# A change to a kernel

A Trainium2 kernel in raw Bass. Each change is traced through the code before it is run; then its result is given, and at the end why.

## The inputs

From the reference program:

~~~python
D_MODEL = 1024
BATCH = 1
SEQ = 512
DEPTH = 2
N_MIXERS = 2
EPS = 1e-6
ATTN_HEADS = 16
ATTN_KV_HEADS = 4
ATTN_HEAD_DIM = D_MODEL // ATTN_HEADS
ATTN_GROUP = ATTN_HEADS // ATTN_KV_HEADS
WINDOW = 128
BLOCK = 128
ROPE_THETA = 500000.0
ROPE_DIM = ATTN_HEAD_DIM // 4
Q_W = ATTN_HEADS * ATTN_HEAD_DIM
KV_W = ATTN_KV_HEADS * ATTN_HEAD_DIM
MEM_LEN = 256
MEM_HEADS = 4
MEM_HEAD_DIM = 128
MEM_W = MEM_HEADS * MEM_HEAD_DIM
LRU_WIDTH = D_MODEL
LRU_BLOCKS = 8
LRU_BLOCK_DIM = LRU_WIDTH // LRU_BLOCKS
LRU_C = 8.0
CONV_WIDTH = 4
CONV_LEFT = (CONV_WIDTH - 1) // 2
ATTN_IN_W = Q_W + 2 * KV_W + MEM_W
LRU_IN_W = 2 * LRU_WIDTH + MEM_W
MIX_OUT_W = Q_W + MEM_W
D_FF = 4 * D_MODEL
NEG = -1e30
GRID_W = 64
WIN_H_MAX = 8
WIN_W = 16
COL_BLOCK = 16
COL_SLAB = 32
NA_HEADS = 8
NA_HEAD_DIM = 64
NA_WIDTH = NA_HEADS * NA_HEAD_DIM
GLA_HEADS = 4
GLA_DK = 64
GLA_DV = 128
GLA_QK_WIDTH = GLA_HEADS * GLA_DK
GLA_V_WIDTH = GLA_HEADS * GLA_DV
GLA_GATE_RANK = 16
GLA_TAU = 16.0
def setup_inputs(seed=0):
    out = dict(first_inputs(seed))
    for name, value in second_inputs(seed + 1).items():
        if name != "x":
            out[name + "_2"] = value
    return out
def setup_inputs(seed=0):
    import zlib
    import numpy as np
    out = dict(_drawn_inputs(seed))
    spreads = {}
    factors = {'mem_norm': 7.019,
     'attn_sinks': 8.0,
     'lru_ba': 36.867,
     'lru_bx': 8.0,
     'ffn1_norm_2': 4.528,
     'na_rpb_2': 3.245,
     'na_gain_2': 16.299,
     'gla_gain_2': 27.004,
     'ffn2_norm_2': 6.389,
     'b_gate_f_2': 2.939,
     'b_gate_b_2': 2.746}
    for name, (base, spread) in spreads.items():
        noise = np.random.default_rng([zlib.crc32(name.encode()), seed]).standard_normal(out[name].shape)
        drawn = base * np.exp(spread * noise) if base else spread * noise
        out[name] = __import__('jax').numpy.asarray(drawn.astype(out[name].dtype))
    for name, factor in factors.items():
        out[name] = (out[name] * factor).astype(out[name].dtype)
    return out
~~~

## The kernel

This version passes the check below. Parts that the changes do not touch are left out, as marked.

~~~python
import math
import numpy as np
import concourse.bass as bass
from concourse import mybir
F32 = mybir.dt.float32
F32R = mybir.dt.float32r
I32 = mybir.dt.int32
U8 = mybir.dt.uint8
ALU = mybir.AluOpType
ACT = mybir.ActivationFunctionType
AX_X = mybir.AxisListType.X
P = 128
D = 1024
DT = D // P
S = 512
SB = S // P
# ... lines 17 to 25 left out
CB = 16
# ... lines 27 to 29 left out
GLA_HEADS, GLA_DK, GLA_DV = 4, 64, 128
GLA_TAU = 16.0
NEG = -1e30
SLAB_T = 16
# ... lines 34 to 48 left out
    def __init__(self, name, kind, slabs, tiles, blocks, layer=None, group=None, norm=None, next_norm=None, src=None,
                 alpha=None, last=False, ntile=None):
        self.name, self.kind, self.slabs, self.tiles, self.blocks = name, kind, slabs, tiles, blocks
        self.ktiles = tiles // blocks
        self.layer, self.group, self.src, self.alpha, self.ntile = layer, group, src, alpha, ntile
        self.norm = norm
        self.next_norm = next_norm
        self.last = last
def plan():
# ... lines 58 to 64 left out
        ph.append(Phase(f"in1_{l}", "proj", ntile // 2, 16, 2, norm=norm, layer=l, ntile=ntile))
# ... lines 66 to 74 left out
    for l in range(DEPTH):
        for f in range(2):
# ... lines 77 to 81 left out
            if f == 0:
                ph.append(Phase(f"in2_{l}", "proj", 12, 16, 2, norm=norm, layer=2 + l, ntile=24))
                ph.append(Phase(f"out2_{l}", "resid", 4, 16, 2, src="mix", alpha=1.0, last=True, next_norm=norm + 1,
                                layer=2 + l))
                norm += 1
    at = dict(slab=0, hid=0, swi=0)
    for p in ph:
        p.at = dict(at)
        at["slab"] += p.slabs
        if p.kind == "relu2":
            at["hid"] += p.slabs * p.blocks
        if p.kind == "swiglu":
            at["hid"] += p.slabs
            at["swi"] += p.slabs
# ... lines 96 to 100 left out
MID = 4
def gained(n):
    return n - (n > MID)
STEPS = [256, 128] + LEVELS
NSTEP = len(STEPS)
# ... lines 106 to 112 stand in the diff
    if H == 128:
        return [((2 * d + m) * P, (2 * m + d) * P, (2 * m + 1 - d) * P, P) for d in range(2) for m in range(2)]
    return [(m * 256, (m + 2 * d) * P, (2 - 2 * d) * P, 256) for m in range(2)]
def program(nc, a, out):
    def sem(name):
        return nc.alloc_semaphore(name)
    base = 16512
    KB = 1024
# ... lines 121 to 127 left out
    w_hi = at("w_hi", [2, SLAB_T * P], F32R, o_spl)
    w_lo = at("w_lo", [2, SLAB_T * P], F32R, o_spl + 16 * KB)
# ... lines 130 to 137 left out
    proj = at("proj", [24, S], F32, o_big)
# ... lines 139 to 146 left out
    mixG_hi = at("mixG_hi", [4, S], F32R, o_big + 64 * KB)
    mixG_lo = at("mixG_lo", [4, S], F32R, o_big + 72 * KB)
# ... lines 149 to 174 left out
    vtok_g = at("vtok_g", [SB, GLA_HEADS * GLA_DV], F32, o_big + 32 * KB)
    gy = at("gy", [2, 2, S], F32, o_big + 48 * KB)
    gl = at("gl", [2, 2, S], F32, o_big + 56 * KB)
    gfin = at("gfin", [2, 2, S], F32, o_big)
# ... lines 179 to 195 left out
    ones = const("ones", [P])
# ... lines 197 to 200 left out
    tmp = const("tmp", [2, S])
# ... lines 202 to 215 left out
    eps_c = const("eps_c", [1])
# ... lines 217 to 220 left out
    def v(name, i=0, n=1):
        return vec[:, VEC[name] + i:VEC[name] + i + n]
    mem_rms = tmp[:, 0, 0:MEM]
    ps = nc.alloc_psum_tensor("ps", [P, 8, BANK], F32)
# ... lines 225 to 232 left out
    mm_done = sem("mm_done")
# ... lines 234 to 258 left out
    esink_done = sem("esink_done")
# ... lines 260 to 263 left out
    rec_done = sem("rec_done")
# ... lines 265 to 298 left out
    fac_ready = sem("fac_ready")
    a_psum = sem("a_psum")
    a_read = sem("a_read")
    go_psum = sem("go_psum")
    gsq_done = sem("gsq_done")
# ... lines 304 to 309 stand in the diff
    cv0 = sem("cv0")
    xch = sem("xch")
    xc_ready = sem("xc_ready")
    g_mm = sem("g_mm")
    te_done = sem("te_done")
# ... lines 315 to 332 left out
    g_step = sem("g_step")
    gy_ready = sem("gy_ready")
    out_st = sem("out_st")
    Q = 4
    EV0 = 2 * Q
    def wait_all_dense(eng, slab):
        eng.wait_ge(evac, EV0 + Q * slab)
    class Unit:
        pass
    def window_units():
        us = []
# ... lines 344 to 363 left out
    def memory_units(l):
        us = []
# ... lines 366 to 380 left out
    def near_units(l):
        us = []
# ... lines 383 to 405 left out
    SECTIONS = {"window": window_units(), "mem0": memory_units(0), "mem1": memory_units(1),
                "near0": near_units(0), "near1": near_units(1)}
    un = fin = 0
    for name, us in SECTIONS.items():
# ... lines 410 to 457 left out
    def _(pool):
# ... lines 459 to 463 left out
        def squares(n, wait):
            if n:
                pool.wait_ge(ss_mm, n)
            wait(0)
            pool.tensor_tensor(ssq[:], x[:, 0, :], x[:, 0, :], ALU.mult).then_inc(ssq_ready, 1)
            with pool.Fori(1, DT) as m:
                wait(m)
                pool.wait_ge(ssq_ready, m + DT * n)
                pool.wait_ge(const_in, 16)
                pool.tensor_tensor(sq[:], tile(m), tile(m), ALU.mult).then_inc(sq_done, 1)
                pool.wait_ge(sq_done, m + (DT - 1) * n)
                pool.tensor_tensor(ssq[:], ssq[:], sq[:], ALU.add).then_inc(ssq_ready, 1)
# ... lines 476 to 493 left out
        def near(p, l):
            us = SECTIONS[f"near{l}"]
            wait_all_dense(pool, p.at["slab"] + p.slabs)
# ... lines 497 to 506 left out
            for j in range(NCB):
                off = NA_OFF[j] + 16
                var = {0: 0, -16: 2}.get(NA_OFF[j], 1)
                if j >= 2:
                    pool.wait_ge(s_read, us[2 * j - 3].n + 1)
# ... lines 512 to 532 left out
        def exponents(l):
            pool.wait_ge(gs_done, l + 1)
            pool.wait_ge(o_psum, SECTIONS[f"near{l}"][-1].n + 1)
            for s, H in enumerate(STEPS):
# ... lines 537 to 539 left out
                for part in range(2):
                    for f in range(2):
                        to = dec[:, s % 2, part, f, :].rearrange("p (n u h) -> p n u h", u=2, h=H)
                        for u in range(2):
                            d = 1 - (part + u) % 2
                            sums = gsum[:, d, f, :]
                            half = sums.rearrange("p (n u h) -> p n u h", u=2, h=H)[:, :, u, :]
                            m = H - 1 + d
                            mid = sums.rearrange("p (n h) -> p n h", h=2 * H)[:, :, m:m + 1].to_broadcast([P, nb, H])
                            last = pool.tensor_tensor(to[:, :, u, :], (half, mid)[1 - u], (mid, half)[1 - u],
                                                      ALU.subtract)
                last.then_inc(diff_done, 1)
        for p in PHASES:
            if p.kind == "gates":
                gelu_arguments(p)
            if p.kind == "proj" and p.layer >= 2:
                near(p, p.layer - 2)
                exponents(p.layer - 2)
            if p.name == "up2_0_0_0":
                squares(MID + 1, lambda m: pool.wait_ge(x_new, m + 1))
            if p.name in ("up2_0_0_0", "up2_1_0_0"):
                load_tables(p, int(p.name[4]))
            if p.kind == "resid" and p.last:
                e = Q // p.blocks
                squares(p.next_norm, lambda m: pool.wait_ge(evac, e * m + (EV0 + Q * p.at["slab"] + e)))
    TERMS = ((0, 0), (0, 1), (1, 0))
    @blk.tensor
    def _(pe):
        def token_rms(n):
            pe.wait_ge(ssq_ready, DT * (n + 1))
# ... lines 570 to 595 stand in the diff
            wait_all_dense(pe, p.at["slab"] - 1)
            for q in range(2):
                pe.wait_ge(lo_done, p.at["slab"] + q + 1)
                for m in range(2):
                    for k in range(4):
                        for n, (wp, xp) in enumerate(TERMS):
                            kk = 4 * q + k
                            last = pe.matmul(ps[:, 4 + m, :], (mem_hi, mem_lo)[xp][:, kk, m * P:(m + 1) * P],
                                             (w_hi, w_lo)[wp][:, q, k * BANK:(k + 1) * BANK],
                                             start=(kk == 0 and n == 0), stop=(kk == 7 and n == 2))
                last.then_inc(mm_done, Q)
        def attention(us):
            def scores(u):
                if u is not us[0]:
                    pe.wait_ge(s_read, u.n)
                for i in range(4):
                    o = score_ps(u, i)
                    if u.kind == "near":
                        o = o.rearrange("p (r c) -> p r c", c=SLAB_C)
                    last = pe.matmul(o, u.q[i], u.k[i], start=True, stop=True)
                last.then_inc(s_ready, 1)
            def turn_probs(u):
                pe.wait_ge(exp_done, u.n + 1)
                if u is not us[0]:
# ... lines 620 to 625 left out
            def weigh(u):
                pe.wait_ge(pt_ready, u.n + 1)
                if u is not us[0]:
# ... lines 629 to 634 left out
            def turn_out(u):
                if u.kind == "near":
                    pe.wait_ge(on_ready, u.nf + 1)
                else:
                    pe.wait_ge(o_ready, u.n + 1)
                if u.f > us[0].f:
                    pe.wait_ge(ot_ready, u.f)
                for t in range(u.ntile):
# ... lines 643 to 653 stand in the diff
            turn_out(us[-1])
            pe.wait_ge(ot_ready, us[-1].f + 1)
        def turn_values(groups, n0):
            for n, group in enumerate(groups):
                if n >= 2:
                    pe.wait_ge(vt_ready, n0 + n - 1)
                for t, src in enumerate(group):
                    last = pe.transpose(ps[:, 4 + n % 2, t * P:(t + 1) * P], src, ident[:])
                last.then_inc(vt_psum, 1)
            pe.wait_ge(vt_ready, n0 + len(groups))
        def window_prep():
            pe.wait_ge(win_in, 48)
            for t in range(10):
                if t >= 2:
                    pe.wait_ge(rope_t, t - 1)
                pe.matmul(ps[:, t % 2, :], rope_swap[:], proj[:, t, :], start=True, stop=True).then_inc(rope_mm, 1)
            turn_values([[proj[:, 10 + i % 2, (2 * n + i // 2) * P:(2 * n + i // 2 + 1) * P] for i in range(4)]
                         for n in range(2)], NVT["window"])
            pe.wait_ge(rope_done, 10)
        def lru_gates(p):
            for n in range(DT):
# ... lines 675 to 677 left out
                pe.wait_ge(evac, EV0 + Q * p.at["slab"] + n)
# ... lines 679 to 683 left out
                last.then_inc(mm_done, 1)
# ... lines 685 to 691 left out
        def gla_prep(l):
# ... lines 693 to 700 left out
            for b in range(SB):
                for h in range(4):
                    last = pe.transpose(ps[:, b, h * P:(h + 1) * P], proj[:, 16 + h, b * P:(b + 1) * P], ident[:])
            last.then_inc(vt_psum, 1)
        def gla(l):
            pe.wait_ge(gprep, l + 1)
            for hd in range(GLA_HEADS):
                f, lo = hd // 2, GLA_DK * (hd % 2)
                for b in range(SB):
                    last = pe.matmul(ps[:, hd, b * P:(b + 1) * P], proj[lo:lo + GLA_DK, 14 + f, b * P:(b + 1) * P],
                                     proj[lo:lo + GLA_DK, 12 + f, b * P:(b + 1) * P], start=True, stop=True)
            last.then_inc(a_psum, 1)
            for j, (s, d) in enumerate(PRODUCTS):
# ... lines 714 to 718 left out
                for hd in range(GLA_HEADS):
                    lo = GLA_DK * (hd % 2)
                    queries, keys = (fac[lo:lo + GLA_DK, s % 2, part, hd // 2, :] for part in range(2))
                    for c0, s0, t0, w in level_products(STEPS[s], d):
                        last = pe.matmul(ps[:, 4 * (j % 2) + hd, c0:c0 + w], keys[:, s0:s0 + P],
# ... lines 724 to 741 stand in the diff
            last = pe.matmul(ps[:, 7, 0:MEM], ones[:], mem_sq[:, k, :], start=(k == 0), stop=(k == DT - 1))
        last.then_inc(mem_ss, 1)
        pe.wait_ge(const_in, 48)
        for p in PHASES:
            s1 = p.at["slab"] + p.slabs
            if p.kind == "memk":
                product(p, lambda k: (mem_hi[:, k, :], mem_lo[:, k, :]), mem_ready, 0, MEM)
            elif p.kind == "memv":
                memory_values(p)
            elif p.kind == "proj":
                if p.layer == 0:
                    pe.wait_ge(mem_rt, 1)
                product(p, lambda k: (xg_hi[:, k, :], xg_lo[:, k, :]), xg_ready, DT * gained(p.norm), rms=p.norm)
                if p.layer >= 2:
                    codes(p.layer - 2)
                wait_all_dense(pe, s1)
                if p.layer == 0:
                    window_prep()
                    attention(SECTIONS["window"])
                    attention(SECTIONS["mem0"])
                elif p.layer == 1:
                    pe.wait_ge(ss_rt, p.norm + 1)
                    attention(SECTIONS["mem1"])
                else:
                    l = p.layer - 2
# ... lines 767 to 774 left out
            elif p.kind == "resid" and p.src == "mix":
                if p.layer == 0:
                    src = lambda k: (mixA_hi[:, k, :], mixA_lo[:, k, :])
                elif p.layer == 1:
                    pe.wait_ge(y_ready, DT)
# ... lines 780 to 789 stand in the diff
                if p.name == "up2_0_0_0":
                    token_rms(MID)
                product(p, lambda k: (xg_hi[:, k, :], xg_lo[:, k, :]), xg_ready, DT * gained(p.norm),
                        rms=p.norm if p.group == 0 else None)
        token_rms(NORMS - 1)
    @blk.scalar
    def _(act):
        def split_high(s, q, w, i=0, stride=0):
            act.wait_ge(slab_in[q], 16 * (s // 2 + 1) + 8 * stride * i)
            if not (isinstance(i, int) and s < 2):
                act.wait_ge(mm_done, Q * (s - 1) + Q * stride * i)
            act.activation(w_hi[:, q, 0:w], w_raw[:, q, 0:w], ACT.Copy).then_inc(hi_done, 1)
        def pick(t, j):
            return t[:, bass.ds(j, 1), :].rearrange("p a s -> p (a s)")
        def each_slab(p, epilogue):
            s0, n2 = p.at["slab"], p.slabs // 2
# ... lines 806 to 811 left out
            if p.next_tiles:
                with act.Fori(0, n2) as i:
# ... lines 814 to 818 left out
        def epilogue(p):
            s0 = p.at["slab"]
            def relu2(i, q):
                for b in range(2):
# ... lines 823 to 825 left out
                    act.activation(pick(hid_hi, j), tmp[:, b, :], ACT.Copy).then_inc(hid_h, 1)
            def swiglu(i, q):
                j = 2 * i + q
                act.wait_ge(evac, 2 * Q * i + (EV0 + Q * (s0 + q) + 2))
                act.activation(tmp[:, 0, :], tmp[:, 0, :], ACT.Silu).then_inc(silu_done, 1)
                act.wait_ge(hval, j + (p.at["hid"] + 1))
                act.wait_ge(const_in, 48)
                act.activation(pick(hid_hi, j), tmp[:, 1, :], ACT.Copy).then_inc(hid_h, 1)
            def resid(i, q):
                if not p.last or p.next_norm in (MID, NORMS - 1):
                    return
                for b in range(p.blocks):
                    m = 2 * p.blocks * i + (p.blocks * q + b)
                    act.wait_ge(evac, 2 * Q * i + (EV0 + Q * (s0 + q) + Q // p.blocks * (b + 1)))
                    act.wait_ge(const_in, 48)
                    g = vec[:, bass.ds(m + (VEC["norm"] + DT * p.next_norm), 1)]
                    act.activation(pick(xg_hi, m), pick(x, m), ACT.Copy, scale=g).then_inc(xg_h, 1)
            return {"relu2": relu2, "swiglu": swiglu, "resid": resid}.get(p.kind, lambda i, q: None)
        def rms(n):
# ... lines 845 to 853 stand in the diff
                last.then_inc(exp_done, 1)
# ... lines 855 to 860 stand in the diff
                act.activation(turned(u), ps[:, 4:4 + u.nk, :], ACT.Copy).then_inc(pt_ready, 1)
                if u.kind == "near" and u.last:
                    act.wait_ge(o_ready, u.n + 1)
                    if u.nf:
                        act.wait_ge(nvar_done, u.nf)
                    act.activation(sq[:], tmp[:, u.f % 2, :], ACT.Square, accum_out=nss[:]).then_inc(nss_done, 1)
        def values(dsts, n0):
            for n, dst in enumerate(dsts):
                act.wait_ge(vt_psum, n0 + n + 1)
                act.activation(dst, ps[:, 4 + n % 2, :], ACT.Copy).then_inc(vt_ready, 1)
        def lru(p, w):
            lam = lam_s
            def first_tap(n):
                if n >= 3:
                    act.wait_ge(y_done, n - 2)
                act.activation(xc[:, n % 3, :], proj[:, n, :], ACT.Identity, bias=v("conv_b", n),
                               scale=v("conv_w", 4 * n + 1)).then_inc(cv0, 1)
            def high(n):
                act.wait_ge(conv_done, n + 1)
                if n >= 2:
                    act.wait_ge(mm_done, Q * p.at["slab"] + n - 1)
                act.activation(xc_hi[:, n % 2, :], xc[:, n % 3, :], ACT.Copy).then_inc(xch, 1)
            def gates(n):
# ... lines 884 to 886 left out
                act.wait_ge(mm_done, Q * p.at["slab"] + n + 1)
# ... lines 888 to 891 left out
                act.wait_ge(evac, EV0 + Q * p.at["slab"] + n + 1)
# ... lines 893 to 905 left out
            def root(n):
                act.wait_ge(sqrt_in, n + 1)
                act.activation(l_w[:], l_w[:], ACT.Sqrt).then_inc(sqrt_done, 1)
# ... lines 909 to 915 left out
            for n in range(DT):
# ... lines 917 to 920 left out
                if n + 2 < DT:
                    high(n + 2)
                act.wait_ge(y_done, n + 1)
                act.activation(mixL_hi[:, n, :], l_y[:, n % 2, :], ACT.Copy).then_inc(y_hi, 1)
                if n + 1 < DT:
                    root(n + 1)
                if n % 4 == 3:
                    split_high(p.at["slab"] + n // 4 + 2, n // 4, w)
        def gla_prep(p, l):
# ... lines 930 to 934 left out
            act.activation(gl[:], gl[:], ACT.Ln, bias=1.0).then_inc(gl_done, 1)
            wait_all_dense(act, p.at["slab"] + p.slabs)
            act.wait_ge(vt_psum, NVT[f"gla{l}"] + 1)
            act.activation(vtok_g[:], ps[:, 0:4, :], ACT.Copy).then_inc(vt_ready, 1)
            act.activation(proj[:, 20:24, :], proj[:, 20:24, :], ACT.Silu)
            act.activation(proj[:, 12:14, :], proj[:, 12:14, :], ACT.Copy, scale=GLA_DK ** -0.5).then_inc(gprep, 1)
        def gla(l):
# ... lines 942 to 960 stand in the diff
        act.activation(mem_rms, ps[:, 7, 0:MEM], ACT.Sqrt, bias=eps_c[:], scale=1.0 / D).then_inc(mem_rt, 1)
        for s in range(2):
            split_high(s, s, SLAB_T * P)
        for k in range(DT):
            act.wait_ge(mem_g, k + 1)
            act.activation(mem_hi[:, k, :], mem_raw[:, k, :], ACT.Copy).then_inc(mem_h, 1)
        act.wait_ge(x_in, 16)
        for m in range(DT):
            act.activation(xg_hi[:, m, :], x[:, m, :], ACT.Copy, scale=v("norm", m)).then_inc(xg_h, 1)
# ... lines 970 to 974 left out
        for n, p in enumerate(PHASES):
            if p.name == "up2_0_0_0":
                rms(MID)
                for m in range(DT):
                    act.wait_ge(x_new, m + 1)
                    act.activation(xg_hi[:, m, :], x[:, m, :], ACT.Copy, scale=v("norm", DT * (MID + 1) + m))\
                        .then_inc(xg_h, 1)
            if p.kind == "proj" or (p.kind in ("relu2", "swiglu") and p.group == 0):
                rms(p.norm)
# ... lines 984 to 1000 left out
            if p.kind == "swiglu" and p.group == 0 and p.name in ("up2_0_0_0", "up2_1_0_0"):
                act.wait_ge(cw_in, 16 * (int(p.name[4]) + 1))
                act.activation(codew_hi[:], codew_raw[:], ACT.Copy).then_inc(cw_hi_done, 1)
        rms(NORMS - 1)
    @blk.vector
    def _(dve):
# ... lines 1007 to 1029 left out
        def epilogue(p):
            s0 = p.at["slab"]
            def block_done(i, q, b):
                dve.wait_ge(mm_done, 2 * Q * i + (Q * (s0 + q) + Q // p.blocks * (b + 1)))
            def read(i, q, b):
                dve.wait_ge(evac, 2 * Q * i + (EV0 + Q * (s0 + q) + Q // p.blocks * (b + 1)))
            def memk(i, q):
                for b in range(2):
                    block_done(i, q, b)
                    dve.tensor_copy(mk[:, p.layer, 2 * q + b, :], ps[:, 2 * q + b, 0:MEM]).then_inc(evac, Q // 2)
            def memv(i, q):
                if q == 1:
                    block_done(i, q, 0)
                    for m in range(2):
                        dve.tensor_copy(mv[:, p.layer, m, :], ps[:, 4 + m, :]).then_inc(evac, Q)
            def scaled(i, q):
                for b in range(2):
                    j = 4 * i + (2 * q + b)
                    block_done(i, q, b)
                    if p.layer >= 2 and isinstance(i, int) and i == 0:
                        shape = dict(j=NCB, c=CB)
                        dve.tensor_tensor(proj[:, j, :].rearrange("p (j r c) -> p r j c", r=ROWS, **shape),
                                          ps[:, 2 * q + b, :].rearrange("p (r j c) -> p r j c", **shape),
                                          r_bc[:].rearrange("p (r j c) -> p r j c", **shape), ALU.mult)\
                            .then_inc(evac, Q // 2)
                    else:
                        dve.tensor_tensor(pick(proj, j), ps[:, 2 * q + b, :], r_bc[:], ALU.mult)\
                            .then_inc(evac, Q // 2)
            def buffers_free(i, q):
                dve.wait_ge(lo_done, 2 * i + (s0 + q + 2))
            def relu2(i, q):
                buffers_free(i, q)
                for b in range(2):
                    block_done(i, q, b)
                    dve.tensor_tensor(tmp[:, b, :], ps[:, 2 * q + b, :], r_bc[:], ALU.mult).then_inc(evac, Q // 2)
# ... lines 1065 to 1073 left out
            def swiglu(i, q):
                j = 2 * i + q
                buffers_free(i, q)
                for b in range(2):
                    block_done(i, q, b)
                    dve.tensor_tensor(tmp[:, b, :], ps[:, 2 * q + b, :], r_bc[:], ALU.mult).then_inc(evac, Q // 2)
                read(i, q, 1)
                dve.wait_ge(silu_done, j + (p.at["swi"] + 1))
                dve.tensor_tensor(tmp[:, 1, :], tmp[:, 0, :], tmp[:, 1, :], ALU.mult).then_inc(hval, 1)
# ... lines 1083 to 1085 left out
            def resid(i, q):
                for b in range(p.blocks):
                    m = 2 * p.blocks * i + (p.blocks * q + b)
                    block_done(i, q, b)
                    dve.scalar_tensor_tensor(out=pick(x, m), in0=ps[:, 2 * q + b, :], scalar=p.alpha, in1=pick(x, m),
                                             op0=ALU.mult, op1=ALU.add).then_inc(evac, Q // p.blocks)
                if not p.last or p.next_norm in (MID, NORMS - 1):
                    return
                for b in range(p.blocks):
# ... lines 1095 to 1097 left out
                    dve.scalar_tensor_tensor(out=pick(xg_lo, m), in0=pick(x, m), scalar=g,
                                             in1=pick(xg_hi, m).bitcast(F32), op0=ALU.mult, op1=ALU.subtract)\
                        .then_inc(xg_ready, 1)
            return {"memk": memk, "memv": memv, "proj": scaled, "relu2": relu2, "swiglu": swiglu,
                    "resid": resid}[p.kind]
        def rms(n):
# ... lines 1104 to 1106 left out
        def attention(us):
            def front(u, n):
                dve.wait_ge(s_ready, u.n + 1)
                if n >= 2:
                    dve.wait_ge(pt_psum, u.n - 1)
                s_ = score_sb(u)
                if u.kind == "near":
                    dve.wait_ge(bias_ready, u.nf + 1)
                if u.mask is not None:
                    dve.scalar_tensor_tensor(out=s_, in0=score_ps(u), scalar=u.scale, in1=u.mask, op0=ALU.mult,
                                             op1=ALU.add).then_inc(s_read, 1)
                else:
                    dve.tensor_scalar(s_, score_ps(u), u.scale, None, ALU.mult).then_inc(s_read, 1)
                dve.wait_ge(s_read, u.n + 1)
                dve.tensor_reduce(mx[:], s_, AX_X, ALU.max).then_inc(mx_done, 1)
# ... lines 1122 to 1127 stand in the diff
                                             op1=ALU.min).then_inc(nm_ready, 1)
                    dve.wait_ge(nm_ready, u.n + 1)
                    dve.tensor_tensor(smx[:, u.n % 2, :], nmx[:, u.n % 2, :], sinks, ALU.subtract)\
                        .then_inc(sm_ready, 1)
                else:
                    dve.tensor_scalar(nmx[:, u.n % 2, :], mx[:], -1.0, None, ALU.mult).then_inc(nm_ready, 1)
            def back(u):
                dve.wait_ge(exp_done, u.n + 1)
                if u.kind == "window":
                    dve.wait_ge(esink_done, u.n + 1)
# ... lines 1138 to 1140 left out
                    dve.reciprocal(rec[:], den[:]).then_inc(rec_done, 1)
                else:
                    dve.reciprocal(rec[:], rowsum[:, u.n % 2, :]).then_inc(rec_done, 1)
                dve.wait_ge(rec_done, u.n + 1)
# ... lines 1145 to 1148 left out
                if u.kind == "near" and u.last:
# ... lines 1150 to 1154 left out
                    dve.tensor_scalar(tmp[:, u.f % 2, :], tmp[:, u.f % 2, :], npow[:], None, ALU.mult)\
                        .then_inc(on_ready, 1)
            def finish(u):
                dve.wait_ge(ot_psum, u.f + 1)
                src = ps[:, u.ot_bank, u.ot_col:u.ot_col + u.ntile * P]
                if u.kind == "near":
                    parts = [(src[:, t * P:(t + 1) * P].rearrange("p (r c) -> p r c", c=CB), u.hi[t], u.lo[t],
                              v("na_gain", 4 * (u.nf // NCB) + t)) for t in range(4)]
                    for s_, hi, lo, g in parts:
# ... lines 1164 to 1166 left out
                    for s_, hi, lo, g in parts:
                        last = dve.scalar_tensor_tensor(out=lo, in0=s_, scalar=g, in1=hi.bitcast(F32), op0=ALU.mult,
                                                        op1=ALU.subtract)
                    last.then_inc(ot_ready, 1)
                else:
                    s_ = src.rearrange("p (t q) -> p t q", t=u.ntile)
# ... lines 1173 to 1182 stand in the diff
            finish(us[-1])
        def rope_tables():
            def link(ins, n=[0]):
                n[0] += 1
                ins.then_inc(rope_step, 1)
                dve.wait_ge(rope_step, n[0])
# ... lines 1189 to 1193 left out
            link(dve.tensor_copy(rope_ang[:], rope_pos[:]))
            link(dve.tensor_scalar(rope_ang[:], rope_ang[:], v("inv_freq"), None, ALU.mult))
            for n, shift in enumerate((0.0, 0.25)):
                r = rope_r[:, n, :]
                link(dve.tensor_scalar(rope_k[:], rope_ang[:], 1 / two_pi, shift, ALU.mult, ALU.add))
                link(dve.tensor_scalar(rope_k[:], rope_k[:], big, None, ALU.add))
                link(dve.tensor_scalar(rope_k[:], rope_k[:], -big, None, ALU.add))
                link(dve.scalar_tensor_tensor(out=r, in0=rope_k[:], scalar=-c1, in1=rope_ang[:], op0=ALU.mult,
                                              op1=ALU.add))
                for cc in (c2, c3):
                    link(dve.scalar_tensor_tensor(out=r, in0=rope_k[:], scalar=-cc, in1=r, op0=ALU.mult, op1=ALU.add))
                if n:
                    link(dve.tensor_scalar(r, r, math.pi / 2, None, ALU.add))
                dve.tensor_scalar(r, r, 3.1415925, -3.1415925, ALU.min, ALU.max).then_inc(rope_arg, 1)
        def window_prep():
            dve.wait_ge(rope_sc, 1)
            for t in range(10):
                dve.wait_ge(rope_mm, t + 1)
                dve.tensor_tensor(tmp[:, t % 2, :], ps[:, t % 2, :], rope_sin[:], ALU.mult).then_inc(rope_t, 1)
                dve.tensor_tensor(proj[:, t, :], proj[:, t, :], rope_cos[:], ALU.mult).then_inc(rope_u, 1)
                dve.wait_ge(rope_t, t + 1)
                dve.wait_ge(rope_u, t + 1)
                dve.tensor_tensor(proj[:, t, :], proj[:, t, :], tmp[:, t % 2, :], ALU.add).then_inc(rope_done, 1)
        def lam_tables():
            n = [0]
            def link(ins):
                n[0] += 1
                ins.then_inc(lam_st, 1)
                dve.wait_ge(lam_st, n[0])
# ... lines 1223 to 1238 left out
        def lru(p, w):
            n_ = [0]
            def link(ins):
                n_[0] += 1
                ins.then_inc(lr_v, 1)
                dve.wait_ge(lr_v, n_[0])
            def conv(n):
# ... lines 1246 to 1249 left out
                for tap, to, frm in taps:
                    ins = dve.scalar_tensor_tensor(out=xc[:, n % 3, to], in0=x0[:, frm],
# ... lines 1252 to 1257 left out
            def low(n):
                dve.wait_ge(xch, n + 1)
                if n >= 2:
                    dve.wait_ge(mm_done, Q * p.at["slab"] + n - 1)
                dve.tensor_tensor(xc_lo[:, n % 2, :], xc[:, n % 3, :], xc_hi[:, n % 2, :].bitcast(F32), ALU.subtract)\
                    .then_inc(xc_ready, 1)
            def decays(n):
                vv, ee = l_v[:, n % 2], l_e[:, n % 2]
                dve.wait_ge(evac, EV0 + Q * p.at["slab"] + n + 1)
                for d in range(2):
                    ins = dve.scalar_tensor_tensor(out=vv[:, d, :], in0=vv[:, d, :], scalar=1.0, in1=xc[:, n % 3, :],
# ... lines 1269 to 1308 left out
        def gla_prep(l):
# ... lines 1310 to 1318 left out
            dve.wait_ge(g_step, GLINK * l + 1)
            dve.wait_ge(ga_done, 2 * l + 1)
            dve.tensor_scalar(gy[:], gy[:], 0.0, None, ALU.min).then_inc(g_step, 1)
            dve.wait_ge(g_step, GLINK * l + 2)
# ... lines 1323 to 1329 left out
        def gla(l):
            link_n = [GLINK * l + 2]
            def link(ins):
                link_n[0] += 1
                ins.then_inc(g_step, 1)
                dve.wait_ge(g_step, link_n[0])
# ... lines 1336 to 1341 left out
            def place(j):
                s, d = PRODUCTS[j]
                dve.wait_ge(a_psum, NPROD * l + j + 1)
                src = ps[:, 4 * (j % 2):4 * (j % 2) + 4, :]
                if j == 0:
                    last = dve.tensor_copy(att[:, :, 0:16:5, :], src.rearrange("p h (b t) -> p h b t", b=SB))
                elif d is not None:
                    i0 = 2 if d == 0 else 8
                    for hd in range(GLA_HEADS):
                        last = dve.tensor_copy(att[:, hd, i0:i0 + 8, :].rearrange("p (m k) t -> p m k t", m=2)
                                               [:, :, 0:2, :],
                                               src[:, hd, :].rearrange("p (m k t) -> p m k t", m=2, k=2))
                elif STEPS[s] == 128:
                    for i0, c0 in ((1, 0), (4, 256)):
                        last = dve.tensor_copy(att[:, :, i0:i0 + 11:10, :],
                                               src[:, :, c0:c0 + 256].rearrange("p h (m t) -> p h m t", m=2))
                else:
                    m = gla_mask[:, LEVELS.index(STEPS[s]), :].unsqueeze(1).to_broadcast([P, SB, P])
                    for hd in range(GLA_HEADS):
                        last = dve.copy_predicated(att[:, hd, 0:16:5, :], m,
                                                   src[:, hd, :].rearrange("p (b t) -> p b t", b=SB))
# ... lines 1363 to 1367 left out
            made = 0
            for j in range(1, NPROD):
                s = PRODUCTS[j][0]
                if made < min(s + 1, NSTEP - 1):
# ... lines 1372 to 1389 stand in the diff
        dve.wait_ge(const_in, 48)
        dve.tensor_scalar(nsink[:], v("sinks", 0, WIN_HEADS), -1.0, None, ALU.mult).then_inc(hb_done, 1)
        for g, (name, d) in enumerate((("ba", 0), ("bx", 0), ("ba", 1), ("bx", 1))):
            dve.tensor_scalar(hb[:].rearrange("p (n g) -> p n g", g=4)[:, :, g:g + 1], v(name, DT * d, DT).unsqueeze(2),
# ... lines 1394 to 1405 left out
        for k in range(DT):
            dve.wait_ge(mem_h, k + 1)
            dve.tensor_tensor(mem_lo[:, k, :], mem_raw[:, k, :], mem_hi[:, k, :].bitcast(F32), ALU.subtract)\
# ... lines 1409 to 1466 left out
def layout(i):
# ... lines 1468 to 1488 left out
    put("gla_gain", feature_tiles(f["gla_gain_2"]))
# ... lines 1490 to 1540 left out
    for l in range(DEPTH):
# ... lines 1542 to 1545 left out
        for n in range(2):
# ... lines 1547 to 1549 left out
            for h, nj in enumerate((12, 10)):
                order = [o for j in range(j0, j0 + nj) for o in (j, 22 + j)]
# ... lines 1552 to 1568 left out
~~~

## The check

Each version is built for the chip and then run in the instruction-level simulator with its race detector on. The run must end, and the outputs must be finite and agree with the reference within bounds. A version can fail by a data race, a semaphore race, a deadlock, NaN or inf, wrong values, a read of memory that it has not written, or a refusal by the build. The simulator fills memory that was never written with NaN and refuses most reads of bytes that still belong to an earlier tile.

## Change 1, to the kernel above

~~~diff
--- before.py
+++ after.py
@@ -106,7 +106,7 @@
 PRODUCTS = [(None, None), (0, 0), (0, 1)] + [(s, None) for s in range(1, NSTEP)]
 NPROD = len(PRODUCTS)
 LAST_OF = [max(j for j, (t, _) in enumerate(PRODUCTS) if t == s) for s in range(NSTEP)]
-GLINK = 14
+GLINK = 10
 def level_products(H, d):
     if H <= 64:
         return [(b * P, b * P, b * P, P) for b in range(SB)]
@@ -304,6 +304,7 @@
     gss_psum = sem("gss_psum")
     grt_done = sem("grt_done")
     gr_done = sem("gr_done")
+    gy_hi = sem("gy_hi")
     gyn_done = sem("gyn_done")
     lam_s1 = sem("lam_s1")
     lam_e = sem("lam_e")
@@ -570,26 +571,33 @@
             if n:
                 pe.wait_ge(ss_rt, n)
             pe.matmul(ps[:, 7, :], ones[:], ssq[:], start=True, stop=True).then_inc(ss_mm, 1)
-        def product(p, src, ready=None, base_ready=0, n=S, rms=None):
+        def product(p, src, ready=None, base_ready=0, n=S, rms=None, late=None):
             s0 = p.at["slab"]
             def slab(i, q):
                 pe.wait_ge(lo_done, 2 * i + (s0 + q + 1))
                 pe.wait_ge(evac, 2 * Q * i + (EV0 + Q * (s0 + q - 1)))
-                for b in range(p.blocks):
-                    for k in range(p.ktiles):
+                order = [(b, k) for b in range(p.blocks) for k in range(p.ktiles)]
+                if late is not None and isinstance(i, int):
+                    order.sort(key=lambda bk: bk[1] >= 4)
+                for b, k in order:
                         if ready is not None:
                             pe.wait_ge(ready, base_ready + k + 1)
+                        if late is not None and k >= 4:
+                            pe.wait_ge(gy_ready, late + k - 3)
                         parts = src(k)
                         t = (b * p.ktiles + k) * P
                         for m, (wp, xp) in enumerate(TERMS):
                             last = pe.matmul(ps[:, 2 * q + b, 0:n], (w_hi, w_lo)[wp][:, q, t:t + P], parts[xp],
                                              start=(k == 0 and m == 0), stop=(k == p.ktiles - 1 and m == 2))
-                    last.then_inc(mm_done, Q // p.blocks)
-            if rms is not None:
+                        if k == p.ktiles - 1:
+                            last.then_inc(mm_done, Q // p.blocks)
+            peeled = rms is not None or late is not None
+            if peeled:
                 slab(0, 0)
-                token_rms(rms)
+                if rms is not None:
+                    token_rms(rms)
                 slab(0, 1)
-            with pe.Fori(0 if rms is None else 1, p.slabs // 2) as i:
+            with pe.Fori(1 if peeled else 0, p.slabs // 2) as i:
                 slab(i, 0)
                 slab(i, 1)
         def memory_values(p):
@@ -643,11 +651,12 @@
                     last = pe.transpose(ps[:, u.ot_bank, u.ot_col + t * P:u.ot_col + (t + 1) * P],
                                         tmp[:, u.f % 2, t * P:(t + 1) * P], ident[:])
                 last.then_inc(ot_psum, 1)
-            scores(us[0])
+            for u in us[:2]:
+                scores(u)
             for n, u in enumerate(us):
-                if n + 1 < len(us):
-                    scores(us[n + 1])
                 turn_probs(u)
+                if n + 2 < len(us):
+                    scores(us[n + 2])
                 if n and us[n - 1].last:
                     turn_out(us[n - 1])
                 weigh(u)
@@ -724,18 +733,21 @@
                                          queries[:, t0:t0 + w], start=True, stop=True)
                 last.then_inc(a_psum, 1)
             pe.wait_ge(a_read, NPROD * (l + 1))
+            def sums(hd):
+                pe.wait_ge(gsq_done, 4 * l + hd + 1)
+                if hd >= 2:
+                    pe.wait_ge(grt_done, 4 * l + hd - 1)
+                pe.matmul(ps[:, 2 + hd % 2, :], ones[:], tmp[:, hd % 2, :], start=True, stop=True)\
+                    .then_inc(gss_psum, 1)
             for hd in range(GLA_HEADS):
                 for s in range(SB):
-                    last = pe.matmul(ps[:, hd, :], vtok_g[:, s, hd * P:(hd + 1) * P],
+                    last = pe.matmul(ps[:, 4 + hd, :], vtok_g[:, s, hd * P:(hd + 1) * P],
                                      att[:, hd, s * SB:(s + 1) * SB, :].rearrange("p b t -> p (b t)"),
                                      start=(s == 0), stop=(s == SB - 1))
                 last.then_inc(go_psum, 1)
-            for hd in range(GLA_HEADS):
-                pe.wait_ge(gsq_done, 4 * l + hd + 1)
-                if hd >= 2:
-                    pe.wait_ge(grt_done, 4 * l + hd - 1)
-                pe.matmul(ps[:, 4 + hd % 2, :], ones[:], tmp[:, hd % 2, :], start=True, stop=True)\
-                    .then_inc(gss_psum, 1)
+                if hd:
+                    sums(hd - 1)
+            sums(GLA_HEADS - 1)
         pe.wait_ge(setup, 2)
         pe.wait_ge(mem_sq_done, 1)
         for k in range(DT):
@@ -780,10 +792,9 @@
                     src = lambda k: ((mixL_hi[:, k, :], mixL_lo[:, k, :]) if k < DT else
                                      (mixM_hi[:, k - DT, :], mixM_lo[:, k - DT, :]))
                 else:
-                    pe.wait_ge(gy_ready, GLA_HEADS * (p.layer - 1))
                     src = lambda k: ((mixN_hi[:, k, :], mixN_lo[:, k, :]) if k < 4 else
                                      (mixG_hi[:, k - 4, :], mixG_lo[:, k - 4, :]))
-                product(p, src)
+                product(p, src, late=GLA_HEADS * (p.layer - 2) if p.layer >= 2 else None)
             elif p.kind == "resid":
                 product(p, lambda k: (hid_hi[:, k, :], hid_lo[:, k, :]), hid_ready, p.at["hid"] - p.ktiles)
             else:
@@ -845,9 +856,11 @@
             act.wait_ge(ss_mm, n + 1)
             act.activation(r_bc[:], ps[:, 7, :], ACT.Sqrt, bias=eps_c[:], scale=1.0 / D).then_inc(ss_rt, 1)
         def attention(us):
-            for n, u in enumerate(us):
+            def exponentials(u, n):
                 s_ = score_sb(u)
                 act.wait_ge(nm_ready, u.n + 1)
+                if n >= 2:
+                    act.wait_ge(rec_done, u.n - 1)
                 for i in range(4):
                     last = act.activation(s_[:, i, :], s_[:, i, :], ACT.Exp, bias=nmx[:, u.n % 2, i:i + 1],
                                           accum_out=rowsum[:, u.n % 2, i:i + 1])
@@ -855,6 +868,10 @@
                 if u.kind == "window":
                     act.wait_ge(sm_ready, u.n + 1)
                     act.activation(esink[:, u.n % 2, :], smx[:, u.n % 2, :], ACT.Exp).then_inc(esink_done, 1)
+            exponentials(us[0], 0)
+            for n, u in enumerate(us):
+                if n + 1 < len(us):
+                    exponentials(us[n + 1], n + 1)
                 act.wait_ge(pt_psum, u.n + 1)
                 if n >= 2:
                     act.wait_ge(o_psum, u.n - 1)
@@ -942,19 +959,34 @@
             for s in range(NSTEP):
                 act.wait_ge(diff_done, NSTEP * l + s + 1)
                 act.activation(dec[:, s % 2], dec[:, s % 2], ACT.Exp, scale=1.0 / GLA_TAU).then_inc(dec_done, 1)
-            for hd in range(GLA_HEADS):
+            def squares(hd):
                 n = 4 * l + hd
                 act.wait_ge(go_psum, n + 1)
                 if hd >= 2:
                     act.wait_ge(gss_psum, n - 1)
-                act.activation(tmp[:, hd % 2, :], ps[:, hd, :], ACT.Square).then_inc(gsq_done, 1)
-            for hd in range(GLA_HEADS):
+                act.activation(tmp[:, hd % 2, :], ps[:, 4 + hd, :], ACT.Square).then_inc(gsq_done, 1)
+            def root(hd):
                 n = 4 * l + hd
                 act.wait_ge(gss_psum, n + 1)
                 if hd >= 2:
                     act.wait_ge(gyn_done, n - 1)
-                act.activation(gfin[:, 0, hd % 2, :], ps[:, 4 + hd % 2, :], ACT.Sqrt, bias=eps_c[:],
+                act.activation(gfin[:, 0, hd % 2, :], ps[:, 2 + hd % 2, :], ACT.Sqrt, bias=eps_c[:],
                                scale=1.0 / GLA_DV).then_inc(grt_done, 1)
+            def high(hd):
+                act.wait_ge(gyn_done, 4 * l + hd + 1)
+                act.activation(mixG_hi[:, hd, :], gfin[:, 1, hd % 2, :], ACT.Copy).then_inc(gy_hi, 1)
+            squares(0)
+            squares(1)
+            root(0)
+            squares(2)
+            root(1)
+            squares(3)
+            high(0)
+            root(2)
+            high(1)
+            root(3)
+            high(2)
+            high(3)
         act.wait_ge(setup, 2)
         act.wait_ge(const_in, 48)
         act.wait_ge(mem_ss, 1)
@@ -1122,6 +1154,8 @@
                 dve.wait_ge(mx_done, u.n + 1)
                 if n >= 2:
                     dve.wait_ge(exp_done, u.n - 1)
+                    if u.kind == "window":
+                        dve.wait_ge(esink_done, u.n - 1)
                 if u.kind == "window":
                     sinks = nsink[:, u.sink:u.sink + 4]
                     dve.scalar_tensor_tensor(out=nmx[:, u.n % 2, :], in0=mx[:], scalar=-1.0, in1=sinks, op0=ALU.mult,
@@ -1173,10 +1207,11 @@
                     dve.tensor_copy(u.hi[0], s_).then_inc(ot_hi, 1)
                     dve.wait_ge(ot_hi, u.f + 1)
                     dve.tensor_tensor(u.lo[0], s_, u.hi[0].bitcast(F32), ALU.subtract).then_inc(ot_ready, 1)
-            front(us[0], 0)
+            for n, u in enumerate(us[:2]):
+                front(u, n)
             for n, u in enumerate(us):
-                if n + 1 < len(us):
-                    front(us[n + 1], n + 1)
+                if n + 2 < len(us):
+                    front(us[n + 2], n + 2)
                 back(u)
                 if n and us[n - 1].last:
                     finish(us[n - 1])
@@ -1372,18 +1407,24 @@
                     made += 1
                     factors(made)
                 place(j)
+            def low(hd):
+                dve.wait_ge(gy_hi, 4 * l + hd + 1)
+                dve.tensor_tensor(mixG_lo[:, hd, :], gfin[:, 1, hd % 2, :], mixG_hi[:, hd, :].bitcast(F32),
+                                  ALU.subtract).then_inc(gy_ready, 1)
+                dve.wait_ge(gy_ready, 4 * l + hd + 1)
             for hd in range(GLA_HEADS):
                 n = 4 * l + hd
                 r, y = gfin[:, 0, hd % 2, :], gfin[:, 1, hd % 2, :]
+                dve.wait_ge(go_psum, n + 1)
+                link(dve.scalar_tensor_tensor(out=y, in0=ps[:, 4 + hd, :], scalar=v("gla_gain", l),
+                                              in1=proj[:, 20 + hd, :], op0=ALU.mult, op1=ALU.mult))
                 dve.wait_ge(grt_done, n + 1)
                 link(dve.reciprocal(r, r))
-                dve.scalar_tensor_tensor(out=y, in0=ps[:, hd, :], scalar=v("gla_gain", l), in1=r, op0=ALU.mult,
-                                         op1=ALU.mult).then_inc(gyn_done, 1)
+                dve.tensor_tensor(y, y, r, ALU.mult).then_inc(gyn_done, 1)
                 dve.wait_ge(gyn_done, n + 1)
-                link(dve.tensor_tensor(y, y, proj[:, 20 + hd, :], ALU.mult))
-                link(dve.tensor_copy(mixG_hi[:, hd, :], y))
-                dve.tensor_tensor(mixG_lo[:, hd, :], y, mixG_hi[:, hd, :].bitcast(F32), ALU.subtract)\
-                    .then_inc(gy_ready, 1)
+                if hd:
+                    low(hd - 1)
+            low(GLA_HEADS - 1)
         dve.memset(ones[:], 1.0).then_inc(setup, 1)
         dve.memset(eps_c[:], EPS).then_inc(setup, 1)
         dve.memset(mx[:], 0.0).then_inc(evac, EV0)
~~~

### Trace

1. Hunks in order.
- `GLINK` 14 to 10 (semaphore `g_step`). New semaphore `gy_hi`.
- PE `product`: `late` argument, sorted order in peeled slabs, per-k wait on `gy_ready`, banks 2q+b, `mm_done`.
- PE `attention`: two `scores` up front, then `scores(us[n + 2])` after `turn_probs`.
- PE `gla`: outputs move to banks 4+hd, sums to banks 2+hd%2, interleaved.
- `out2` phases: the whole `gy_ready` wait is replaced by `late`.
- ACT `attention`: `exponentials` one unit ahead, with a `rec_done` wait.
- ACT `gla`: new order, plus `high` writing `mixG_hi`.
- DVE `front`: `esink_done` wait. DVE `attention`: two fronts ahead.
- DVE `gla`: `y` from PSUM before the root; `low` writes `mixG_lo`.

2. `GLINK`. `link_n = [GLINK * l + 2]` leaves two counts for `gla_prep`. Old links per head were reciprocal, gate product and copy: 2 + 12 = 14. New links per head are the gain product and the reciprocal: 2 + 8 = 10. For l = 1 the base is 12, and `gla_prep` waits `GLINK * l + 1` = 11. The counts agree.

3. `product` with `late`. `out2` has 4 slabs, 16 tiles and 2 blocks, so ktiles = 8. Peeled order is (0,0..3), (1,0..3), (0,4..7), (1,4..7). Do interleaved groups clear each other's bits? Block 0 uses bank 2q and block 1 bank 2q+1, and `start` clears only its own bank, so no. `mm_done` gains 2 at (0,7) and 2 at (1,7), Q = 4 per slab, as `block_done` expects. `late` is 0 or 4; k = 4 waits late+1 and k = 7 waits late+4. `Fori(1, 2)` runs slabs 2 and 3. All four slabs are covered.

4. Early banks of `out2`. Slab (0,0) writes banks 0 and 1 while the last heads are still in banks 4 to 7 and sums in 2 and 3. Readers of banks 0 to 3 from `place` were closed by `pe.wait_ge(a_read, NPROD * (l + 1))`. Slab (0,1), on banks 2 and 3, comes after k = 7 of slab (0,0) waited for all four `gy_ready`, which follow the last `grt_done`. Closed.

5. Attention, slots. Score banks: `scores(u)` waits `s_read >= u.n`, so unit 1 waits for front 0. Score SBUF slot: front 2 waits `pt_psum >= u.n - 1`, unit 0 turned. `nmx`: front 2 waits `exp_done >= u.n - 1`. `smx`: the new `esink_done` wait closes it. `rowsum` and `esink`: exponentials 2 wait `rec_done >= u.n - 1`, that is unit 0, after its denominator was taken. All double-buffer distances are two and each has its wait. A section's first two units rest on `pe.wait_ge(ot_ready, us[-1].f + 1)` before new scores.

6. Attention, circular waits.
- PE: scores 0, scores 1, turn 0, scores 2, weigh 0, turn 1, scores 3, turn_out 0, weigh 1.
- ACT: exp 0, exp 1, turned 0, exp 2, turned 1.
- DVE: front 0, 1, 2, back 0, front 3, back 1, finish 0.

Front 2 needs scores 2, after turn 0, which needs only exp 0. Exp 2 needs `rec_done` of unit 0; back 0 needs exp 0 for that. Front 3 needs turn 1, which needs exp 1 and turned 0; ACT has issued both before exp 2. Back 1 needs weigh 1, behind turn_out 0, which needs back 0. In a middle trip exp(n+1) needs front(n+1) and back(n-1), both before front(n+2). For near, the ACT square of unit n follows turned n and waits only `o_ready` of n. Pool's bias for column j waits the read of unit 2j-3, an earlier front. Pool's lines 512 to 532 are left out; the printed waits close no cycle.

7. `gla`, deadlock.
- PE: go 0, go 1, sums 0, go 2, sums 1, go 3, sums 2, sums 3.
- ACT: sq 0, sq 1, root 0, sq 2, root 1, sq 3, high 0, root 2, high 1, root 3, high 2, high 3.

sums 2 needs `gsq_done` 3 and `grt_done` 1: both earlier. high 0 needs `gyn_done` 1, from DVE's first trip. DVE trip 1 needs root 1, then `low(0)` needs high 0. root 3 needs `gyn_done` 2, from trip 1. `low(1)` ends trip 2 and needs high 1. No cycle.

8. `gfin` reuse. `y` of head 2 overwrites slot 0; ACT's `high(0)` read it, and `low(0)` waited `gy_hi` 1 and then `gy_ready` 1 at the end of trip 1. Head 3 follows `low(1)` likewise. `r` of head 2 is written by root 2 after `gyn_done` 1. Closed. The gates `proj[:, 20 + hd, :]` are written by ACT's `Silu` before `gprep`; PE waits `gprep`, then DVE waits `go_psum`. ScalarE is strict FIFO by the Trainium skill's TensorE page. Closed.

9. Earlier write of `gfin` and `mixG_hi`. Formerly all go matmuls were done first; now head 0's values are written while PE still reads `att` and `vtok_g`. `vtok_g` lies at o_big + 32 to 40 KB, `gfin` at 0 to 8 KB, `mixG` at 64 to 80 KB: disjoint. The address of `att` is left out, so its overlap with either is not decided.

10. Readers of banks 4+hd. ACT: `act.wait_ge(go_psum, n + 1)`, then `act.activation(tmp[:, hd % 2, :], ps[:, 4 + hd, :], ACT.Square)`. DVE: `dve.wait_ge(go_psum, n + 1)`, then `scalar_tensor_tensor(out=y, in0=ps[:, 4 + hd, :], ...)`. Does anything order the two? For head 0 both wait `go_psum` = 1 in l = 0. DVE's next wait, `grt_done`, stands after its read; ACT's square waits on nothing from DVE. In the old text the DVE read stood after `dve.wait_ge(grt_done, n + 1)`, and root follows sums, which follows `gsq_done`, so it was ordered. Now the two engines read all 128 partitions of bank 4 at once, 512 columns each.

11. Is a read against a read harmless? By bytes, yes. By the PSUM page of the Trainium skill, no: ScalarE and VectorE reads of one bank and quadrant at once raise `PSUM_COLLISION`, and colliding readers mostly return wrong data. Head 0 meets it first: both engines may already be idle on the same semaphore value. The later heads have the same missing edge, though their ACT reads may run earlier.

12. Other legality. The `y` op has one PSUM tensor input and SBUF output; `tensor_tensor(y, y, r)` and `low` are all SBUF. No new operand breaks a rule.

13. Weighing. Counts, slots and wait cycles close. What remains is the unordered ACT and DVE read of bank 4+hd, a bank conflict that the check names; the unseen place of `att` is a lesser doubt of the same class. The uncertainty is whether the detector takes a pair of reads as a conflict. The forecast is a failure by a PSUM bank conflict in the first `gla`, with a pass as the near alternative.

Verdict before the run: it fails with a data race (chance of passing: 47 in 100).

### Result

The version failed with a data race.

~~~text
PsumBankConflict: PSUM bank conflict (core 0): Activation READ(ps) and the earlier DVE READ(ps) both use PSUM bank 4, partitions 0-31, and nothing orders them: the earlier instruction is DVE instruction #1206 and engine Activation is only synchronized with DVE instructions through #1205.
Prior Instruction I-15111 : DVE TensorScalarPtr wait:S[go_psum]>=1 out=[dt.float32@gfin_103_set+1024:[[2048, 128], [1, 512]]] in=[dt.float32@ps_set+2048:[[4096, 128], [1, 512]], dt.float32@vec_116_set+200:[[227, 128], [1, 1]], dt.float32@proj_63_set+10240:[[12288, 128], [1, 512]]] op0=AluOpType.mult reverse0=False op1=AluOpType.mult reverse1=False apply_transpose=False is_tensor_scalar_addr=False is_scalar_tensor_tensor=True is_tensor_tensor_scan=False negate_second_output=False  update:S[g_step]++1
Current Instruction I-11522 : ACT Activation wait:S[go_psum]>=1 out=[dt.float32@tmp_120_set:[[1024, 128], [1, 512]]] in=[dt.float32@ps_set+2048:[[4096, 128], [1, 512]], 0, 1, 0] func=ActivationFunctionType.Square  update:S[gsq_done]++1
~~~

## Trying a fix

Step 10 found this fault. The message's DVE #1206 is the gain product of head 0, reading `ps_set+2048`, bank 4, on `go_psum` >= 1. The Activation Square waits on the same value and is ordered only through DVE #1205. A repair must put the two reads in one order, for all four heads.

~~~diff
--- before.py
+++ after.py
@@ -1417,4 +1417,5 @@
                 r, y = gfin[:, 0, hd % 2, :], gfin[:, 1, hd % 2, :]
                 dve.wait_ge(go_psum, n + 1)
+                dve.wait_ge(gsq_done, n + 1)
                 link(dve.scalar_tensor_tensor(out=y, in0=ps[:, 4 + hd, :], scalar=v("gla_gain", l),
                                               in1=proj[:, 20 + hd, :], op0=ALU.mult, op1=ALU.mult))
~~~

Each DVE gain product now follows the Square of its head. ACT's squares 2 and 3 need only earlier sums and roots 0 and 1, which need nothing from a later DVE trip, so no cycle appears. `gsq_done` gains no increment and `GLINK` stays 10. The remaining risk is the left-out address of `att`: `mixG_hi` and `gfin` are now written while PE still reads it. That keeps the chance below certain. Chance of passing: 85 in 100.

The patched version passed the check.

The run confirms that the order closes the fault, on the simulator only, as the patched version was not run on a chip. The patch cures it and gives up the overlap of head 0's two reads. The cause's "for all four heads" is too wide: FIFO ACT already ordered heads 1 to 3. The forecast's "need only" omits `go_psum`, and `mixG_hi` is not written while PE reads `att`: `high(0)` follows `squares(3)`.

## Why change 1 failed

The deciding rule comes from the message and the Trainium skill's PSUM page: two engines on one bank and quadrant collide even when both only read. Before the change the DVE read stood behind `grt_done`; the root follows the sum, which follows `gsq_done`, so the square had ended. On a chip an overlap raises `PSUM_COLLISION` and mostly returns wrong data, so a chip would be harmed if the reads coincide (not run).

The trace in hindsight. The forecast was right, by the true cause: steps 10 and 11 decided it. Step 11 is false in "The later heads have the same missing edge": ACT issues `squares(1)` before `root(0)`, `squares(2)` before `root(1)` and `squares(3)` before `root(2)`, and DVE has waited for `grt_done` of the head before, so on a FIFO ScalarE only head 0 of each layer is open. Step 10 is false in "DVE's next wait, `grt_done`": the `g_step` wait inside `link` comes first; neither comes before the read. Step 9 is false for `mixG_hi` in "now head 0's values are written while PE still reads": `high(0)` stands behind `squares(3)`, which waits for the fourth `go_psum`; the point holds for `gfin`. Step 6 is false in "waits only `o_ready` of n": the square is printed under `if u.kind == "near" and u.last:` and, where `u.nf` is not 0, also waits `act.wait_ge(nvar_done, u.nf)`; the patched version keeps that wait and ends. Step 13 is false in "a bank conflict that the check names": the check's list has a data race but no bank conflict, and the result shows that the conflict is counted as a data race. The result settles that the detector counts two reads. The patched version reports no fault over `att`, whose address step 9 left undecided, nor over the slots and waits of steps 3 to 8. Step 6 left Pool's unseen lines open.

To carry over. When a change moves a PSUM read earlier by waiting on the matmul's semaphore, look for another engine that reads the same bank in the same quadrant, and check for each head that a chain of waits and engine order puts one read after the other.
